# A change to a kernel

A Trainium2 kernel in Tile for eight cores. Each change is traced through the code before it is run; then its result is given, and at the end why.

## The inputs

From the reference program:

~~~python
D_MODEL = 2048
BATCH = 1
SEQ = 256
DEPTH = 2
N_MIXERS = 2
N_A_LAYERS = (DEPTH + 1) // 2
N_B_LAYERS = DEPTH // 2
SWA_HEADS = 32
SWA_KV_HEADS = 4
SWA_HEAD_DIM = D_MODEL // SWA_HEADS
SWA_GROUP = SWA_HEADS // SWA_KV_HEADS
SWA_WINDOW = 128
SWA_BLOCK = SWA_WINDOW
SWA_QKV_COLS = (SWA_HEADS + 2 * SWA_KV_HEADS) * SWA_HEAD_DIM
DIFF_HEADS = 16
DIFF_HEAD_DIM = D_MODEL // (2 * DIFF_HEADS)
DIFF_V_DIM = 2 * DIFF_HEAD_DIM
Q_BLOCK = 128
MEM_LEN = 256
X_HEADS = 4
X_HEAD_DIM = 128
X_WIDTH = X_HEADS * X_HEAD_DIM
D_FF = 5632
CONV_WIDTH = 3
RMS_EPS = 1e-6
NEG_INF = -1e30
kernel_name = "hybrid_swa_sink_diffattn_memxattn_convffn"
_drawn_inputs = setup_float32
def setup_float32(seed: int = 0) -> dict:
    key = jax.random.key(0)
    ks = iter(jax.random.split(key, 32))
    f32 = jnp.float32
    def normal(shape, scale):
        return jax.random.normal(next(ks), shape, f32) * scale
    def gain(shape):
        return 1.0 + normal(shape, 0.02)
    out_scale = (2.0 * DEPTH) ** -0.5
    return {
        "x": normal((BATCH, SEQ, D_MODEL), 1.0),
        "mem": normal((BATCH, MEM_LEN, D_MODEL), 1.0),
        "norm_mix": gain((DEPTH, D_MODEL)),
        "norm_cross": gain((DEPTH, D_MODEL)),
        "norm_mem": gain((DEPTH, D_MODEL)),
        "norm_ffn": gain((DEPTH, D_MODEL)),
        "norm_final": gain((D_MODEL,)),
        "swa_w_qkv": normal((N_A_LAYERS, D_MODEL, SWA_QKV_COLS), D_MODEL ** -0.5),
        "swa_w_o": normal((N_A_LAYERS, SWA_HEADS * SWA_HEAD_DIM, D_MODEL), (SWA_HEADS * SWA_HEAD_DIM) ** -0.5 * out_scale),
        "swa_sinks": normal((N_A_LAYERS, SWA_HEADS), 0.5),
        "diff_w_qkv": normal((N_B_LAYERS, D_MODEL, 3 * D_MODEL), D_MODEL ** -0.5),
        "diff_w_o": normal((N_B_LAYERS, DIFF_HEADS * DIFF_V_DIM, D_MODEL), (DIFF_HEADS * DIFF_V_DIM) ** -0.5 * out_scale),
        "diff_lambda_q1": normal((N_B_LAYERS, DIFF_HEAD_DIM), 0.1),
        "diff_lambda_k1": normal((N_B_LAYERS, DIFF_HEAD_DIM), 0.1),
        "diff_lambda_q2": normal((N_B_LAYERS, DIFF_HEAD_DIM), 0.1),
        "diff_lambda_k2": normal((N_B_LAYERS, DIFF_HEAD_DIM), 0.1),
        "diff_subln": gain((N_B_LAYERS, DIFF_V_DIM)),
        "x_w_q": normal((DEPTH, D_MODEL, X_WIDTH), D_MODEL ** -0.5),
        "x_w_kv": normal((DEPTH, D_MODEL, 2 * X_WIDTH), D_MODEL ** -0.5),
        "x_w_o": normal((DEPTH, X_WIDTH, D_MODEL), X_WIDTH ** -0.5 * out_scale),
        "ffn_w_up": normal((DEPTH, D_MODEL, 2 * D_FF), D_MODEL ** -0.5),
        "ffn_conv_w": normal((DEPTH, CONV_WIDTH, 2 * D_FF), CONV_WIDTH ** -0.5),
        "ffn_conv_b": normal((DEPTH, 2 * D_FF), 0.02),
        "ffn_w_down": normal((DEPTH, D_FF, D_MODEL), D_FF ** -0.5 * out_scale),
    }
def setup_float32(seed=0):
    import zlib
    import numpy as np
    out = dict(_drawn_inputs(seed))
    spreads = {}
    factors = {'norm_mix': 4.917,
     'norm_cross': 8.0,
     'norm_mem': 8.0,
     'norm_ffn': 4.617,
     'norm_final': 2.787,
     'swa_sinks': 3.119,
     'diff_lambda_q2': 8.0,
     'diff_subln': 8.0,
     'ffn_conv_b': 4.715}
    for name, (base, spread) in spreads.items():
        noise = np.random.default_rng([zlib.crc32(name.encode()), seed]).standard_normal(out[name].shape)
        drawn = base * np.exp(spread * noise) if base else spread * noise
        out[name] = __import__('jax').numpy.asarray(drawn.astype(out[name].dtype))
    for name, factor in factors.items():
        out[name] = (out[name] * factor).astype(out[name].dtype)
    return out
def setup_inputs():
    return {k: jnp.asarray(v).astype(jnp.bfloat16) for k, v in setup_float32(0).items()}
~~~

## The kernel

This version passes the check below. Parts that the changes do not touch are left out, as marked.

~~~python
import math
import numpy as np
import concourse.bass as bass
from concourse import mybir
BF = mybir.dt.bfloat16
F32 = mybir.dt.float32
F16 = mybir.dt.float16
ALU = mybir.AluOpType
ACT = mybir.ActivationFunctionType
AX = mybir.AxisListType
WB8 = 6
WB4 = 7
GROUPS = [list(range(8))]
ALL = ("core_a", "core_b", "hbm")
EPS = 1e-6
LAMBDA_INIT = 0.8 - 0.6 * math.exp(-0.3 * 1)
def input_shard_spec():
    return {
        "swa_w_o": (None, ALL, None),
        "swa_sinks": (None, ALL),
        "diff_w_o": (None, ALL, None),
        "ffn_w_down": (None, ALL, None),
    }
def _distance_tables():
    i = np.arange(128)[:, None].astype(np.float32)
    j = np.arange(128)[None, :].astype(np.float32)
    masked = np.float32(1e30)
    cur = np.where(i >= j, i - j, masked)
    swa_prev = np.where(j > i, i - j + 128, masked)
    full_prev = i - j + 128
# ... lines 31 to 34 left out
        for k in range(4):
            t[r, k] = -(2.0 ** (-8.0 * (4 * r + k + 1) / 32))
        for k in range(2):
            t[r, 4 + k] = -(2.0 ** (-8.0 * (2 * r + k + 1) / 16))
    return t
def kernel(tc, ins, outs):
    nc = tc.nc
    from contextlib import ExitStack
    with ExitStack() as es:
        _body(tc, nc, ins, outs[0], es)
def _body(tc, nc, ins, out, es):
    V, S, T, G = nc.vector, nc.scalar, nc.tensor, nc.gpsimd
    const = es.enter_context(tc.sbuf_pool(name="const", bufs=1))
    wp = es.enter_context(tc.sbuf_pool(name="wp", bufs=1))
    wk = es.enter_context(tc.sbuf_pool(name="wk", bufs=2))
# ... lines 50 to 70 stand in the diff
        nc.sync.dma_start(out=t[:], in_=src.rearrange("(a p) n -> p a n", p=128))
        return t
    def w4(src):
        shape = [128, src.shape[0] // 128, src.shape[1]]
        t = wp.tile(shape, BF, name="w4", tag="w4", bufs=WB4)
        nc.sync.dma_start(out=t[:], in_=src.rearrange("(a p) n -> p a n", p=128))
        return t
    dist_d = nc.inline_tensor(_distance_tables(), name="dist_tab")
    slope_d = nc.inline_tensor(_slope_table(), name="slope_tab")
    ident_d = nc.inline_tensor(np.eye(128, dtype=np.float32), name="ident_tab")
    identf = ctile([128, 128], F32, "identf")
    S.dma_start(out=identf[:], in_=ident_d[:, :])
    g_nat = ctile([128, 128], BF, "g_nat")
    for n, key in enumerate(("norm_mix", "norm_cross", "norm_mem", "norm_ffn")):
        S.dma_start(out=g_nat[32 * n:32 * n + 32, :], in_=ins[key][:, :].rearrange("l (a p) -> (l a) p", p=128))
    gf_nat = ctile([16, 128], BF, "gf_nat")
    S.dma_start(out=gf_nat[:], in_=ins["norm_final"][:].rearrange("(a p) -> a p", p=128))
    ident = ctile([128, 128], BF, "ident")
    V.tensor_copy(ident[:], identf[:])
    ones_d = ctile([128, 128], F32, "ones_d")
    V.memset(ones_d[:], 1.0 / 2048)
    ones_v = ctile([128, 128], BF, "ones_v")
    V.memset(ones_v[:], 1.0 / 128)
# ... lines 94 to 100 stand in the diff
    G_MIX, G_CROSS, G_MEM, G_FFN, G_FIN = 0, 2, 4, 6, 8
    wq_src = ins["swa_w_qkv"][0]
    w_q0 = w8(wq_src[:, bass.ds(pid * 256, 256)])
    w_kv0 = wp.tile([128, 16, 128], BF, name="w4", tag="w4", bufs=WB4)
    hp = pid // 2
    nc.sync.dma_start(out=w_kv0[:, :, 0:64], in_=wq_src[:, bass.ds(hp * 64 + 2048, 64)].rearrange("(a p) n -> p a n", p=128))
    nc.sync.dma_start(out=w_kv0[:, :, 64:128], in_=wq_src[:, bass.ds(hp * 64 + 2304, 64)].rearrange("(a p) n -> p a n", p=128))
    dist = ctile([128, 384], F32, "dist")
    S.dma_start(out=dist[:], in_=dist_d[:, :])
    slope = ctile([128, 8], F32, "slope")
    G.dma_start(out=slope[:], in_=slope_d[bass.ds(pidg, 1), :].partition_broadcast(128) if False else slope_d[bass.ds(pidg, 1), :].broadcast_to([128, 8]))
    sinkb16 = ctile([128, 4], BF, "sinkb16")
    G.dma_start(out=sinkb16[:], in_=ins["swa_sinks"][:, :].broadcast_to([128, 4]))
    sinkb = ctile([128, 4], F32, "sinkb")
    V.tensor_copy(sinkb[:], sinkb16[:])
# ... lines 116 to 119 left out
    lq = ctile([128, 4, 64], BF, "lq")
    for n, key in enumerate(("diff_lambda_q1", "diff_lambda_k1", "diff_lambda_q2", "diff_lambda_k2")):
        G.dma_start(out=lq[:, n, :], in_=ins[key][:, :].broadcast_to([128, 64]))
    gsub16 = ctile([128, 1], BF, "gsub16")
    G.dma_start(out=gsub16[:], in_=ins["diff_subln"][0, :].rearrange("(p o) -> p o", o=1))
    gsub = ctile([128, 1], F32, "gsub")
    lamv = ctile([128, 4], F32, "lamv")
    cw_nat = ctile([88, 128], BF, "cw_nat")
    for l in range(2):
        b0 = 44 * l
        for kind in range(2):
            base = pidg * 704 + 5632 * kind
            G.dma_start(
                out=cw_nat[b0 + 15 * kind:b0 + 15 * kind + 15, :],
                in_=ins["ffn_conv_w"][l, :, bass.ds(base, 640)].rearrange("k (c p) -> k c p", p=128),
            )
            G.dma_start(
                out=cw_nat[b0 + 30:b0 + 33, 64 * kind:64 * kind + 64],
                in_=ins["ffn_conv_w"][l, :, bass.ds(base + 640, 64)],
            )
            G.dma_start(
                out=cw_nat[b0 + 33 + 5 * kind:b0 + 38 + 5 * kind, :],
                in_=ins["ffn_conv_b"][l, bass.ds(base, 640)].rearrange("(c p) -> c p", p=128),
            )
            G.dma_start(
                out=cw_nat[b0 + 43:b0 + 44, 64 * kind:64 * kind + 64],
                in_=ins["ffn_conv_b"][l:l + 1, bass.ds(base + 640, 64)],
            )
    cw = ctile([128, 88], F32, "cw")
    ag_q = [ctile([128, 8, 256], F16, f"ag_q{X}") for X in range(2)]
    ag_f = ag_q
    a2a_o = [ctile([128, 8, 512], F16, f"a2a_o{X}") for X in range(2)]
    a2a_f = [t[:].rearrange("p r f -> p (r f)")[:, 0:2048].rearrange("p (r f) -> p r f", r=8) for t in a2a_o]
    kvall = [ctile([128, 8, 192], F32, "kvall0"), ctile([128, 8, 256], F16, "kvall1")]
    kall = [kvall[0][:, :, 0:128], kvall[1][:, :, 0:128]]
    vall = [kvall[0][:].bitcast(F16)[:, :, 256:384], kvall[1][:, :, 128:256]]
    evout = [t[:].rearrange("p r f -> p (r f)").bitcast(BF) for t in ag_q]
# ... lines 157 to 164 stand in the diff
    def gather(dst, src, pattern="R p f -> S p R f"):
        sem = cc.sems[used[0]]
        used[0] += 1
        inc = cc.remote_dma_broadcast_einops(dst, src[:], remote_sem=sem, repeat=pattern)
        cc.wait_inc(sem, inc, acquire=[dst])
    def alltoall(dst, src):
        dst = dst[:]
        sem = cc.sems[used[0]]
        used[0] += 1
        inc = cc.remote_dma_broadcast_einops(dst, src[:], remote_sem=sem, rearrange="R p S f -> S p R f")
        cc.wait_inc(sem, inc, acquire=[dst])
    h = [ctile([128, 256], F32, f"h{X}") for X in range(2)]
    def kt(t, a):
        return t[:].rearrange("p r (a t) -> p r a t", a=16)[:, :, a, :]
    def rstd_rows(t):
        junk = wk.tile([128, 2048], BF, name="junk", tag="send")
        ms = wk.tile([128, 1], F32, name="ms", tag="ms")
        S.activation(junk[:], t[:], ACT.Square, accum_out=ms[:])
        ln = wk.tile([128, 1], F32, name="lnr", tag="lnr")
        S.activation(ln[:], ms[:], ACT.Ln, bias=eps[:], scale=1.0 / 2048)
        r = wk.tile([128, 1], F32, name="rr", tag="rr")
        S.activation(r[:], ln[:], ACT.Exp, scale=-0.5)
        return r
    def split_diag(r):
        hi = wk.tile([128, 128], BF, name="dgh", tag="dgh", bufs=1)
        V.tensor_scalar(hi[:], ident[:], r[:], None, ALU.mult)
        lo = wk.tile([128, 128], BF, name="dgl", tag="dgl", bufs=1)
# ... lines 192 to 198 stand in the diff
                T.matmul(ps[:, 128 * k:128 * k + 128], t[:, 128 * a:128 * a + 128], dg[n][:], start=(n == 0), stop=(n == 1))
        return ps[:].rearrange("p (a t) -> p a t", a=4)
    def gained(dst_hi, dst_lo, ps, gi, q):
        g = gT[:, gi, 4 * q:4 * q + 4].unsqueeze(2).broadcast_to([128, 4, 128])
        if dst_lo is None:
            V.tensor_tensor(dst_hi[:, 4 * q:4 * q + 4, :], ps, g, ALU.mult)
            return
        t32 = wk.tile([128, 4, 128], F32, name="t32", tag="t32", bufs=1)
# ... lines 207 to 240 stand in the diff
            V.tensor_tensor(dst, hg[:], rb, ALU.mult)
        else:
            V.tensor_tensor(hg[:], hg[:], rb, ALU.mult)
# ... lines 244 to 261 stand in the diff
                    T.matmul(ps[:, 128 * k:128 * k + 128], lhs(j, a), rhs(j), start=(j == 0), stop=(j == nk - 1))
            d = None if split else send[:].rearrange("p s (a t) -> p a s t", a=16)[:, 4 * q:4 * q + 4]
            src = ps[:].rearrange("p (a s t) -> p a s t", a=4, s=8)
            if split:
                d, dl = [
                    send[:, :, 256 * n:256 * n + 256].rearrange("p s (a t) -> p a s t", a=16)[:, 4 * q:4 * q + 4]
                    for n in range(2)
                ]
                S.copy(d, src)
                V.tensor_tensor(dl, src, d, ALU.subtract)
            elif (q + alt) % 2 == 0:
                V.tensor_copy(d, src)
            else:
                S.copy(d, src)
        alltoall(dst, send)
    kz0 = ctile([128, 2, 256], F32, "kz0")
    v0 = ctile([128, 2, 2, 64], F16, "v0")
    kz1 = ctile([128, 2, 2, 256], F16, "kz1")
# ... lines 280 to 324 stand in the diff
        return qT
# ... lines 326 to 372 stand in the diff
        for m in range(2):
            eng = V.tensor_copy if m == 0 else S.copy
            eng(
# ... lines 376 to 388 stand in the diff
        return qT
# ... lines 390 to 445 stand in the diff
        for a in range(16):
            T.matmul(ps[:, 128:256], memT[l][:, a, :], wv[:, a, :], start=(a == 0), stop=(a == 15))
        if l == 0:
            kv = wk.tile([128, 192], F32, name="kvs0", tag="kvs", bufs=1)
            vd = kv[:].bitcast(F16)[:, 256:384]
        else:
            kv = wk.tile([128, 256], F16, name="kvs1", tag="kvs", bufs=1)
            vd = kv[:, 128:256]
        S.mul(kv[:, 0:128], ps[:, 0:128], 128.0 ** -0.5)
        S.copy(vd, ps[:, 128:256])
        gather(kvall[l][:], kv)
    qz = [[ctile([128, 4, 128], (F32, F16)[l], f"qz{l}{X}") for X in range(2)] for l in range(2)]
    for X in range(2):
        for l in range(2):
            G.memset(qz[l][X][:], 0.0)
    def cross(X, l, wq, wo):
        n = 2 - l
        if l == 0:
# ... lines 464 to 472 stand in the diff
        qd = qz[l][X][:].rearrange("p c n -> p (c n)")
        qd = bass.AP(tensor=qd.tensor, offset=qd.offset, ap=[qd.ap[0], [160, 4], [1, 16]])
        pq = ps[:, 0:128].rearrange("p (c t) -> p c t", c=4)
# ... lines 476 to 510 stand in the diff
    act5 = [ctile([128, 128], F16, f"act5_{X}") for X in range(2)]
    for X in range(2):
        G.memset(act5[X][:], 0.0)
    def ffn(X, l, wg, wu, wd):
        hn = ag_f[X]
        if X == 0:
            uu[l] = wk.tile([128, 11, 258], F16, name="uu", tag="uu", bufs=1)
            G.memset(uu[l][:, :, 0:2], 0.0)
        u = uu[l]
        off = 2 + 128 * X
        b0 = 44 * l
        ab = wk.tile([128, 11, 128], F16, name="ab", tag="ab")
        def wcol(kind, c):
            w = (wg, wu)[kind][c // 2]
            return lambda a: w[:, a, 128 * (c % 2):128 * (c % 2) + (128 if c < 5 else 64)]
        def conv(slot, ps_ap, w_of, bias):
            acc = wk.tile([128, 128], F32, name="acc", tag="acc", bufs=4)
# ... lines 528 to 530 left out
        def gate(g, n, up, dst):
            gm = wk.tile([128, 3, 128], F16, name="gm", tag="gm")
            e = wk.tile([128, 3, 128], F32, name="ge", tag="ge", bufs=1)
            p = g.shape[0]
# ... lines 535 to 539 left out
            V.tensor_tensor(dst, g, up, ALU.mult)
            V.tensor_tensor(dst, dst, gmv, ALU.mult)
        act = wk.tile([128, 5, 128], F16, name="act", tag="act")
        for c in range(6):
            ps = psum("pf")
            if c < 5:
                for kind in range(2):
                    w = wcol(kind, c)
                    for a in range(16):
                        T.matmul(ps[:, 128 * kind:128 * kind + 128], w(a), kt(hn, a), start=(a == 0), stop=(a == 15))
                S.copy(u[:, c:c + 6:5, off:off + 128], ps[:, 0:256].rearrange("p (k t) -> p k t", k=2))
                for kind in range(2):
                    conv(5 * kind + c, ps[:, 128 * kind:128 * kind + 128], lambda k, kind=kind: b0 + 15 * kind + 5 * k + c, b0 + 33 + 5 * kind + c)
            else:
                wmix = wmix_of(wg, wu)
                for a in range(16):
                    T.matmul(ps[:, 0:128], wmix(a), kt(hn, a), start=(a == 0), stop=(a == 15))
                S.copy(u[:, 10, off:off + 128], ps[:, 0:128])
                conv(10, ps[:, 0:128], lambda k: b0 + 30 + k, b0 + 43)
            if c == 2:
                gate(ab[:, 0:3, :], 3, ab[:, 5:8, :], act[:, 0:3, :])
            elif c == 4:
                gate(ab[:, 3:5, :], 2, ab[:, 8:10, :], act[:, 3:5, :])
            elif c == 5:
                up5 = wk.tile([64, 1, 128], F16, name="up5", tag="up5")
                S.copy(up5[:, 0, :], ab[64:128, 10, :])
                gate(ab[0:64, 10:11, :], 1, up5[:], act5[X][0:64].unsqueeze(1))
        project_out(
            X, lambda j, a: wd[j][:, 0, 128 * a:128 * a + 128],
            lambda j: act[:, j, :] if j < 5 else act5[X][:], 6, a2a_f[X], X, "pf",
        )
    def wmix_of(wg, wu):
        w = wg[2]
        return lambda a: w[:, a, 128:256]
    def load_ffn(l):
        src = ins["ffn_w_up"][l]
        wg, wu = [], []
        for n in range(3):
            for kind, lst in ((0, wg), (1, wu)):
                base = 5632 * kind + 256 * n
                if n < 2:
                    lst.append(w8(src[:, bass.ds(pid * 704 + base, 256)]))
                else:
                    t = wp.tile([128, 16, 256], BF, name="w8", tag="w8", bufs=WB8)
                    if kind == 0:
                        nc.sync.dma_start(out=t[:, :, 0:192], in_=src[:, bass.ds(pid * 704 + base, 192)].rearrange("(a p) n -> p a n", p=128))
                        lst.append(t)
                    else:
                        nc.sync.dma_start(out=t[:, :, 0:128], in_=src[:, bass.ds(pid * 704 + base, 128)].rearrange("(a p) n -> p a n", p=128))
                        nc.sync.dma_start(out=wg[2][:, :, 192:256], in_=src[:, bass.ds(pid * 704 + base + 128, 64)].rearrange("(a p) n -> p a n", p=128))
                        lst.append(t)
        wd = []
        for c in range(6):
            t = wp.tile([128, 1, 2048], BF, name="w4", tag="w4", bufs=WB4)
            if c < 5:
                nc.sync.dma_start(out=t[:, 0, :], in_=ins["ffn_w_down"][l, 128 * c:128 * c + 128, :])
            else:
                G.memset(t[64:128, 0, :], 0.0)
                nc.sync.dma_start(out=t[0:64, 0, :], in_=ins["ffn_w_down"][l, 640:704, :])
            wd.append(t)
        return wg, wu, wd
# ... lines 601 to 645 stand in the diff
    for k in range(2):
        V.tensor_scalar(bm1[:, k, 0:128], dist[:, 256:384], slope[:, 4 + k:5 + k], None, ALU.mult)
        V.tensor_scalar(bm1[:, k, 128:256], dist[:, 128:256], slope[:, 4 + k:5 + k], None, ALU.mult)
    V.tensor_scalar(gsub[:], gsub16[:], 1.0 - LAMBDA_INIT, None, ALU.mult)
    lp = ctile([128, 2, 64], F32, "lp")
    for n in range(2):
        V.tensor_tensor(lp[:, n, :], lq[:, 2 * n, :], lq[:, 2 * n + 1, :], ALU.mult)
    ls = ctile([128, 2], F32, "ls")
    V.tensor_reduce(ls[:], lp[:], AX.X, ALU.add)
    le = ctile([128, 2], F32, "le")
    S.activation(le[:], ls[:], ACT.Exp)
    V.memset(lamv[:], 1.0)
    for k in (1, 3):
        V.tensor_tensor(lamv[:, k:k + 1], le[:, 1:2], le[:, 0:1], ALU.subtract)
        V.tensor_scalar(lamv[:, k:k + 1], lamv[:, k:k + 1], -LAMBDA_INIT, None, ALU.add)
# ... lines 661 to 676 stand in the diff
    after_ffn(0, 1)
    after_ffn(1, 1)
~~~

## The check

Each version is built for the chip and then run in the instruction-level simulator with its race detector on. The run must end, and the outputs must be finite and agree with the reference within bounds. A version can fail by a data race, a semaphore race, a deadlock, NaN or inf, wrong values, a read of memory that it has not written, or a refusal by the build. The simulator fills memory that was never written with NaN and refuses most reads of bytes that still belong to an earlier tile. Tile gives a tile its slot at its first write; tiles of one tag take their slots in the order in which the code first writes them, while other ready work may be reordered; a deadlock over slots is found when the kernel is built. The race detector takes semaphore waits and drains, with what follows from them, as order. Queue order serves between TensorE's matmuls and transposes, except in the row-tile case below; on another engine it does not order a compute instruction's write after an earlier compute instruction's read, whatever the distance. It also counts as data races, when nothing orders them, two engines on one PSUM bank and 32-partition quadrant, reads included; two matmuls from different row tiles of one tiling mode into one bank and quadrant; and two Pool instructions in which different Q7 cores both read or both write the same 16 partitions, the cores being counted from each operand's start partition. A wait on an engine's compute instruction covers its earlier compute instructions. Most reads of SBUF or PSUM bytes last written under another tensor's name are refused, padding included.

## Change 1, to the kernel above

~~~diff
--- before.py
+++ after.py
@@ -50,21 +50,20 @@
     pp = es.enter_context(tc.psum_pool(name="pp", bufs=8))
     def ctile(shape, dt, name):
         return const.tile(shape, dt, name=name)
-    def psum(tag="ps"):
-        return pp.tile([128, 512], F32, name=tag, tag=tag, bufs={"ps": 5, "pf": 3}[tag])
+    def wt(shape, dt, name, X):
+        return wk.tile(shape, dt, name=f"{name}{X}", tag=f"{name}{X}", bufs=1)
+    def psum(tag):
+        return pp.tile([128, 512], F32, name=tag, tag=tag, bufs={"p0": 3, "p1": 3, "pf": 2}[tag])
     S.preload_act_table_set("natural_log_exp_and_others")
     pid = nc.sync.partition_id()
     pidg = nc.gpsimd.partition_id()
-    xt = []
+    xs = wp.tile([32, 2048], BF, name="xsh", tag="w4", bufs=WB4)
     for X in range(2):
-        t = wp.tile([128, 2048], BF, name="xt", tag="w4", bufs=WB4)
-        nc.sync.dma_start(out=t[:], in_=ins["x"][0, X * 128:(X + 1) * 128, :])
-        xt.append(t)
-    xs = []
-    for X in range(2):
-        t = wp.tile([16, 2048], BF, name="xsh", tag="w4", bufs=WB4)
-        nc.sync.dma_start(out=t[:], in_=ins["x"][0, bass.ds(pid * 16 + X * 128, 16), :])
-        xs.append(t)
+        nc.sync.dma_start(out=xs[16 * X:16 * X + 16, :], in_=ins["x"][0, bass.ds(pid * 16 + X * 128, 16), :])
+    mt = wp.tile([128, 2048], BF, name="mt", tag="w4", bufs=WB4)
+    nc.sync.dma_start(out=mt[:], in_=ins["mem"][0, bass.ds((pid % 2) * 128, 128), :])
+    mem_lo = wp.tile([128, 16, 128], F16, name="mlo", tag="w4", bufs=WB4)
+    hn0 = [wp.tile([128, 8, 512], F16, name=f"hn0_{X}", tag="w8", bufs=WB8) for X in range(2)]
     def w8(src):
         shape = [128, src.shape[0] // 128, src.shape[1]]
         t = wp.tile(shape, BF, name="w8", tag="w8", bufs=WB8)
@@ -94,7 +93,7 @@
     eps = ctile([128, 1], F32, "eps")
     V.memset(eps[:], EPS)
     gT = ctile([128, 9, 16], F32, "gT")
-    ps = psum()
+    ps = psum("pf")
     T.matmul(ps[:, 0:128], g_nat[:], ident[:], start=True, stop=True)
     T.matmul(ps[:, 128:144], gf_nat[:], ident[0:16, 0:16], start=True, stop=True)
     V.tensor_copy(gT[:].rearrange("p n a -> p (n a)"), ps[:, 0:144])
@@ -157,8 +156,8 @@
     cc = es.enter_context(
         tc.collective(
             replica_groups=GROUPS,
-            shared_outs=[t[:] for t in (*ag_q, *a2a_o, *kvall)],
-            sems=18,
+            shared_outs=[t[:] for t in (*hn0, *ag_q, *a2a_o, *kvall)],
+            sems=20,
         )
     )
     used = [0]
@@ -192,7 +191,7 @@
         V.scalar_tensor_tensor(lo[:], ident[:], r[:], hi[:], ALU.mult, ALU.subtract)
         return hi, lo
     def transposed_scaled(t, dg, q):
-        ps = psum()
+        ps = psum("pf")
         for k in range(4):
             a = 4 * q + k
             for n in range(2):
@@ -207,34 +206,33 @@
         V.tensor_tensor(t32[:], ps, g, ALU.mult)
         S.copy(dst_hi[:, 4 * q:4 * q + 4, :], t32[:])
         V.tensor_tensor(dst_lo[:, 4 * q:4 * q + 4, :], t32[:], dst_hi[:, 4 * q:4 * q + 4, :], ALU.subtract)
-    hn0 = [None, None]
+    def init_resid():
+        ps = psum("p0")
+        for a in range(16):
+            T.matmul(ps[:, 32 * a:32 * a + 32], xs[:, 128 * a:128 * a + 128], ident[0:32, 0:32], start=True, stop=True)
+        for X in range(2):
+            eng = V.tensor_copy if X == 0 else S.copy
+            eng(h[X][:].rearrange("p (a t) -> p a t", a=16), ps[:].rearrange("p (a x t) -> p x a t", a=16, x=2)[:, X])
     def init_half(X):
-        dg = split_diag(rstd_rows(xt[X]))
-        lo = wp.tile([128, 16, 128], F16, name="hlo", tag="w4", bufs=WB4)
-        hi = ag_q[X][:].rearrange("p r f -> p (r f)").rearrange("p (a t) -> p a t", a=16)
-        for q in range(4):
-            gained(hi, lo, transposed_scaled(xt[X], dg, q), G_MIX, q)
-        hn0[X] = (hi, lo)
-    def init_resid(X):
-        ps = psum()
-        for a in range(16):
-            T.matmul(ps[:, 16 * a:16 * a + 16], xs[X][:, 128 * a:128 * a + 128], ident[0:16, 0:16], start=True, stop=True)
-        V.tensor_copy(h[X][:], ps[:, 0:256])
+        both = wt([128, 2, 256], F16, "hnc", X)
+        hi, lo = [both[:, n].rearrange("p (a t) -> p a t", a=16) for n in range(2)]
+        norm_local(X, G_MIX, hi, lo)
+        gather(hn0[X][:], both[:].rearrange("p n f -> p (n f)"))
     def norm_local(X, gi, dst, lo=None):
-        sq = wk.tile([128, 256], F32, name="sqf", tag="ln2", bufs=1)
+        sq = wt([128, 256], F32, "ln2", X)
         S.activation(sq[:], h[X][:], ACT.Square)
-        red = wk.tile([128, 16], F32, name="red", tag="red")
+        red = wt([128, 16], F32, "red", X)
         V.tensor_reduce(red[:], sq[:].rearrange("p (a t) -> p t a", a=16), AX.X, ALU.add)
-        ps = psum()
+        ps = psum(f"p{X}")
         T.matmul(ps[:, 0:16], ones_d[:], red[:], start=True, stop=True)
-        hg = wk.tile([128, 16, 16], F32, name="hg", tag="hg", bufs=1)
+        hg = wt([128, 16, 16], F32, "hg", X)
         V.tensor_tensor(
             hg[:], h[X][:].rearrange("p (a t) -> p a t", a=16),
             gT[:, gi, :].unsqueeze(2).broadcast_to([128, 16, 16]), ALU.mult,
         )
-        ln = wk.tile([128, 16], F32, name="lnl", tag="lnl")
+        ln = wt([128, 16], F32, "lnl", X)
         S.activation(ln[:], ps[:, 0:16], ACT.Ln, bias=eps[:])
-        r = wk.tile([128, 16], F32, name="rl", tag="rl")
+        r = wt([128, 16], F32, "rl", X)
         S.activation(r[:], ln[:], ACT.Exp, scale=-0.5)
         rb = r[:].unsqueeze(1).broadcast_to([128, 16, 16])
         if lo is None:
@@ -244,18 +242,18 @@
             S.copy(dst, hg[:])
             V.tensor_tensor(lo, hg[:], dst, ALU.subtract)
     def add_received(X, buf, n=1):
-        ps = psum()
+        ps = psum(f"p{X}")
         for r in range(8):
             for k in range(n):
                 T.matmul(ps[:, 0:256], ident[:], buf[:, r, 256 * k:256 * k + 256], start=(r == 0 and k == 0), stop=(r == 7 and k == n - 1))
         V.tensor_tensor(h[X][:], h[X][:], ps[:, 0:256], ALU.add)
-    def project_out(X, lhs, rhs, nk, dst, alt, tag="ps", split=False):
+    def project_out(X, lhs, rhs, nk, dst, alt, tag=None, split=False):
         if split:
             send = wk.tile([128, 8, 512], F16, name="send8", tag="send8", bufs=1)
         else:
             send = wk.tile([128, 8, 256], F16, name="send", tag="send")
         for q in range(4):
-            ps = psum(tag)
+            ps = psum(tag or f"p{X}")
             for k in range(4):
                 a = 4 * q + k
                 for j in range(nk):
@@ -280,45 +278,45 @@
     v1 = ctile([128, 2, 256], F16, "v1")
     G.memset(kz0[:], 0.0)
     G.memset(kz1[:], 0.0)
-    def softmax_heads(sc, kn, sink):
-        mx = wk.tile([128, 4], F32, name="mx", tag="mx")
+    def softmax_heads(X, sc, kn, sink):
+        mx = wt([128, 4], F32, "mx", X)
         V.tensor_reduce(mx[:], sc, AX.X, ALU.max)
         if sink:
             V.tensor_tensor(mx[:], mx[:], sinkb[:], ALU.max)
-        nm = wk.tile([128, 4], F32, name="nm", tag="nm")
+        nm = wt([128, 4], F32, "nm", X)
         V.tensor_scalar(nm[:], mx[:], -1.0, None, ALU.mult)
-        P = wk.tile([128, 4, 256], F16, name="P", tag="P")
-        sums = wk.tile([128, 4], F32, name="sums", tag="sums")
+        P = wt([128, 4, kn], F16, "P", X)
+        sums = wt([128, 4], F32, "sums", X)
         for k in range(4):
             S.activation(P[:, k, 0:kn], sc[:, k, :], ACT.Exp, bias=nm[:, k:k + 1], accum_out=sums[:, k:k + 1])
         if sink:
-            se = wk.tile([128, 4], F32, name="se", tag="se")
+            se = wt([128, 4], F32, "se", X)
             V.tensor_tensor(se[:], sinkb[:], nm[:], ALU.add)
             S.activation(se[:], se[:], ACT.Exp)
             V.tensor_tensor(sums[:], sums[:], se[:], ALU.add)
-        r = wk.tile([128, 4], F32, name="rs", tag="rs")
+        r = wt([128, 4], F32, "rs", X)
         V.reciprocal(r[:], sums[:])
         return P, r
-    def diags(r):
-        D = wk.tile([128, 4, 128], F16, name="D", tag="D", bufs=1)
+    def diags(X, r):
+        D = wt([128, 4, 128], F16, "D", X)
         for k in range(4):
             V.tensor_scalar(D[:, k, :], ident[:], r[:, k:k + 1], None, ALU.mult)
         return D
     def qkv0(X):
-        hn = hn0[X]
-        ps = psum()
+        hn = [hn0[X][:, :, 256 * n:256 * n + 256].rearrange("p r (a t) -> p a r t", a=16) for n in range(2)]
+        ps = psum(f"p{X}")
         for j in range(3):
             for a in range(16):
                 for n in range(2):
                     w = w_q0[:, a, 128 * j:128 * j + 128] if j < 2 else w_kv0[:, a, :]
-                    T.matmul(ps[:, 128 * j:128 * j + 128], w, hn[n][:, a, :], start=(a == 0 and n == 0), stop=(a == 15 and n == 1))
-        qT = wk.tile([128, 2, 128], F32, name="qT0", tag="qT0")
+                    T.matmul(ps[:, 128 * j:128 * j + 128], w, hn[n][:, a], start=(a == 0 and n == 0), stop=(a == 15 and n == 1))
+        qT = wt([128, 2, 128], F32, "qT0", X)
         S.mul(qT[:].rearrange("p j t -> p (j t)"), ps[:, 0:256], 0.125)
         V.tensor_copy(kz0[0:64, 0, 128 * X:128 * X + 128], ps[0:64, 256:384])
         V.tensor_copy(kz0[64:128, 1, 128 * X:128 * X + 128], ps[0:64, 256:384])
-        kvT = wk.tile([128, 128], F32, name="kvT", tag="kvT", bufs=1)
+        kvT = wt([128, 128], F32, "kvT", X)
         S.copy(kvT[:], ps[:, 256:384])
-        ps = psum()
+        ps = psum(f"p{X}")
         T.matmul(ps[:, 0:128], kvT[:], identf[:], start=True, stop=True)
         S.copy(v0[:, X, 0, :], ps[:, 64:128])
         V.tensor_tensor(v0[:, X, 1, :], ps[:, 64:128], v0[:, X, 0, :], ALU.subtract)
@@ -326,47 +324,47 @@
     def attn0(X, qT, wo):
         kn = 128 * (X + 1)
         lo = 128 * (1 - X)
-        sc = wk.tile([128, 4, 256], F32, name="sc", tag="sc", bufs=1)
-        for j in range(2):
-            ps = psum()
+        sc = wt([128, 4, kn], F32, "sc", X)
+        for j in range(2):
+            ps = psum(f"p{X}")
             for i in range(2):
                 T.matmul(ps[:, kn * i:kn * i + kn], qT[:, j, :], kz0[:, i, 0:kn], start=True, stop=True)
             V.tensor_tensor(
                 sc[:, 2 * j:2 * j + 2, 0:kn], ps[:, 0:2 * kn].rearrange("p (i k) -> p i k", i=2),
                 bm0[:, 2 * j:2 * j + 2, lo:256], ALU.add,
             )
-        P, r = softmax_heads(sc[:, :, 0:kn], kn, True)
-        PT = wk.tile([128, 2, 4, 128], F16, name="PT", tag="PT")
+        P, r = softmax_heads(X, sc[:, :, 0:kn], kn, True)
+        PT = wt([128, X + 1, 4, 128], F16, "PT", X)
         for b in range(X + 1):
-            ps = psum()
+            ps = psum(f"p{X}")
             for k in range(4):
                 T.matmul(ps[:, 128 * k:128 * k + 128], P[:, k, 128 * b:128 * b + 128], ident[:], start=True, stop=True)
             eng = V.tensor_copy if b == 0 else S.copy
             eng(PT[:, b].rearrange("p k t -> p (k t)"), ps[:])
-        ps = psum()
+        ps = psum(f"p{X}")
         for k in range(4):
             for b in range(X + 1):
                 for n in range(2):
                     T.matmul(ps[:, 64 * k:64 * k + 64], PT[:, b, k, :], v0[:, b, n, :], start=(b == 0 and n == 0), stop=(b == X and n == 1))
-        o = wk.tile([128, 4, 64], F32, name="o32", tag="o32", bufs=1)
+        o = wt([128, 4, 64], F32, "o32", X)
         V.tensor_tensor(o[:], ps[:, 0:256].rearrange("p (k c) -> p k c", k=4), r[:].unsqueeze(2).broadcast_to([128, 4, 64]), ALU.mult)
-        ps = psum()
+        ps = psum(f"p{X}")
         of = o[:].rearrange("p k c -> p (k c)")
         for j in range(2):
             T.matmul(ps[:, 128 * j:128 * j + 128], of[:, 128 * j:128 * j + 128], identf[:], start=True, stop=True)
-        oT = wk.tile([128, 4, 128], F16, name="oT0", tag="oT0", bufs=1)
+        oT = wt([128, 4, 128], F16, "oT0", X)
         S.copy(oT[:, 0:2].rearrange("p j t -> p (j t)"), ps[:, 0:256])
         V.tensor_tensor(oT[:, 2:4].rearrange("p j t -> p (j t)"), ps[:, 0:256], oT[:, 0:2].rearrange("p j t -> p (j t)"), ALU.subtract)
         project_out(X, lambda j, a: wo[j % 2][:, 0, 128 * a:128 * a + 128], lambda j: oT[:, j, :], 4, a2a_o[X], X, split=True)
     def qkv1(X, wq, wkk, wv):
         hn = ag_q[X]
-        qT = wk.tile([128, 2, 128], F16, name="qT", tag="qT")
-        ps = psum()
+        qT = wt([128, 2, 128], F16, "qT", X)
+        ps = psum(f"p{X}")
         for j in range(2):
             for a in range(16):
                 T.matmul(ps[:, 128 * j:128 * j + 128], wq[:, a, 128 * j:128 * j + 128], kt(hn, a), start=(a == 0), stop=(a == 15))
         S.mul(qT[:].rearrange("p j t -> p (j t)"), ps[:, 0:256], 0.125)
-        ps = psum()
+        ps = psum(f"p{X}")
         for j in range(2):
             for a in range(16):
                 T.matmul(ps[:, 128 * j:128 * j + 128], wkk[:, a, 128 * j:128 * j + 128], kt(hn, a), start=(a == 0), stop=(a == 15))
@@ -376,13 +374,13 @@
                 kz1[64 * m:64 * m + 64, :, m, 128 * X:128 * X + 128],
                 ps[64 * m:64 * m + 64, 0:256].rearrange("p (j t) -> p j t", j=2),
             )
-        ps = psum()
+        ps = psum(f"p{X}")
         for j in range(2):
             for a in range(16):
                 T.matmul(ps[:, 128 * j:128 * j + 128], wv[:, a, 128 * j:128 * j + 128], kt(hn, a), start=(a == 0), stop=(a == 15))
-        vT = wk.tile([128, 256], F16, name="vT", tag="vT")
+        vT = wt([128, 256], F16, "vT", X)
         S.copy(vT[:], ps[:, 0:256])
-        ps = psum()
+        ps = psum(f"p{X}")
         for j in range(2):
             T.matmul(ps[:, 128 * j:128 * j + 128], vT[:, 128 * j:128 * j + 128], ident[:], start=True, stop=True)
         V.tensor_copy(v1[:, X, :], ps[:, 0:256])
@@ -390,56 +388,51 @@
     def attn1(X, qT, wo):
         kn = 128 * (X + 1)
         lo = 128 * (1 - X)
-        sc = wk.tile([128, 4, 256], F32, name="sc", tag="sc", bufs=1)
-        for j in range(2):
-            ps = psum()
+        sc = wt([128, 4, kn], F32, "sc", X)
+        for j in range(2):
+            ps = psum(f"p{X}")
             for m in range(2):
                 T.matmul(ps[:, kn * m:kn * m + kn], qT[:, j, :], kz1[:, j, m, 0:kn], start=True, stop=True)
             V.tensor_tensor(
                 sc[:, 2 * j:2 * j + 2, 0:kn], ps[:, 0:2 * kn].rearrange("p (i k) -> p i k", i=2),
                 bm1[:, j, lo:256].unsqueeze(1).broadcast_to([128, 2, kn]), ALU.add,
             )
-        P, r = softmax_heads(sc[:, :, 0:kn], kn, False)
+        P, r = softmax_heads(X, sc[:, :, 0:kn], kn, False)
         V.tensor_tensor(r[:], r[:], lamv[:], ALU.mult)
-        D = diags(r)
-        AT = wk.tile([128, 2, 4, 128], F16, name="PT", tag="PT")
+        D = diags(X, r)
+        AT = wt([128, X + 1, 4, 128], F16, "PT", X)
         for b in range(X + 1):
-            ps = psum()
+            ps = psum(f"p{X}")
             for j in range(2):
                 for m in range(2):
                     T.matmul(ps[:, 128 * j:128 * j + 128], P[:, 2 * j + m, 128 * b:128 * b + 128], D[:, 2 * j + m, :], start=(m == 0), stop=(m == 1))
             eng = V.tensor_copy if b == 0 else S.copy
             eng(AT[:, b, 0:2].rearrange("p k t -> p (k t)"), ps[:, 0:256])
-        po = psum()
+        po = psum(f"p{X}")
         for j in range(2):
             for b in range(X + 1):
                 T.matmul(po[:, 128 * j:128 * j + 128], v1[:, b, 128 * j:128 * j + 128], AT[:, b, j, :], start=(b == 0), stop=(b == X))
-        sq = wk.tile([128, 256], BF, name="sq", tag="sq", bufs=1)
+        sq = wt([128, 256], BF, "sq", X)
         S.activation(sq[:], po[:, 0:256], ACT.Square)
-        pn = psum()
+        pn = psum(f"p{X}")
         T.matmul(pn[:, 0:256], ones_v[:], sq[:], start=True, stop=True)
-        ln = wk.tile([128, 256], F32, name="ln2", tag="ln2", bufs=1)
+        ln = wt([128, 256], F32, "ln2", X)
         S.activation(ln[:], pn[:, 0:256], ACT.Ln, bias=eps[:])
         S.activation(ln[:], ln[:], ACT.Exp, scale=-0.5)
-        oT = wk.tile([128, 2, 128], F16, name="oT", tag="oT")
+        oT = wt([128, 2, 128], F16, "oT", X)
         V.scalar_tensor_tensor(oT[:].rearrange("p j t -> p (j t)"), po[:, 0:256], gsub[:], ln[:], ALU.mult, ALU.mult)
         project_out(X, lambda j, a: wo[j][:, 0, 128 * a:128 * a + 128], lambda j: oT[:, j, :], 2, a2a_f[X], X)
-    mt = wp.tile([128, 2048], BF, name="mt", tag="w4", bufs=WB4)
-    def mem_prepare():
-        nc.sync.dma_start(out=mt[:], in_=ins["mem"][0, bass.ds((pid % 2) * 128, 128), :])
-    memT2 = wk.tile([128, 2, 16, 128], F16, name="memT2", tag="uu", bufs=1)
+    memT2 = wt([128, 2, 16, 128], F16, "uu", X)
     memT = [memT2[:, l] for l in range(2)]
     def mem_norm():
         dg = split_diag(rstd_rows(mt))
-        lo = wk.tile([128, 16, 128], F16, name="mlo", tag="send8", bufs=1)
         for q in range(4):
             ps = transposed_scaled(mt, dg, q)
-            gained(memT[0], lo, ps, G_MEM, q)
+            gained(memT[0], mem_lo, ps, G_MEM, q)
             gained(memT[1], None, ps, G_MEM + 1, q)
-        return lo
-    def mem_kv(l, wkk, wv, lo):
-        parts = [memT[l], lo][:2 - l]
-        ps = psum()
+    def mem_kv(l, wkk, wv):
+        parts = [memT[l], mem_lo][:2 - l]
+        ps = psum("pf")
         for a in range(16):
             for n, m in enumerate(parts):
                 T.matmul(ps[:, 0:128], wkk[:, a, :], m[:, a, :], start=(a == 0 and n == 0), stop=(a == 15 and n == 1 - l))
@@ -464,9 +457,9 @@
             add_received(X, a2a_o[X], 2)
         else:
             add_received(X, a2a_f[X])
-        hn = wk.tile([128, 16, 32], F16, name="hnc", tag="hnc")
+        hn = wt([128, 16, 32], F16, "hnc", X)
         norm_local(X, G_CROSS + l, hn[:, :, 0:16], hn[:, :, 16:32] if l == 0 else None)
-        ps = psum()
+        ps = psum(f"p{X}")
         for c in range(4):
             for a in range(16):
                 T.matmul(ps[:, 32 * c:32 * c + 16 * n], wq[a // 8][:, a % 8, 128 * c:128 * c + 128], hn[:, a, 0:16 * n], start=(a == 0), stop=(a == 15))
@@ -476,35 +469,35 @@
         V.tensor_copy(qd, pq[:, :, 0:16])
         if l == 0:
             V.tensor_tensor(qd, qd, pq[:, :, 16:32], ALU.add)
-        ps = psum()
+        ps = psum(f"p{X}")
         for c in range(4):
             T.matmul(ps[:, 0:256], qz[l][X][:, c, :], kall[l][:, 2 * c:2 * c + 2, :], start=(c == 0), stop=(c == 3))
-        mx = wk.tile([128, 1], F32, name="cmx", tag="cmx")
+        mx = wt([128, 1], F32, "cmx", X)
         V.tensor_reduce(mx[:], ps[:, 0:256], AX.X, ALU.max, negate=True)
-        P = wk.tile([128, 256], F16, name="cP", tag="cP")
-        sm = wk.tile([128, 1], F32, name="csm", tag="csm")
+        P = wt([128, 256], F16, "cP", X)
+        sm = wt([128, 1], F32, "csm", X)
         S.activation(P[:], ps[:, 0:256], ACT.Exp, bias=mx[:], accum_out=sm[:])
-        r = wk.tile([128, 1], F32, name="crs", tag="crs")
+        r = wt([128, 1], F32, "crs", X)
         V.reciprocal(r[:], sm[:])
-        D = wk.tile([128, 128], F16, name="cD", tag="cD")
+        D = wt([128, 128], F16, "cD", X)
         V.tensor_scalar(D[:], ident[:], r[:], None, ALU.mult)
-        ps = psum()
+        ps = psum(f"p{X}")
         for b in range(2):
             T.matmul(ps[:, 128 * b:128 * b + 128], P[:, 128 * b:128 * b + 128], D[:], start=True, stop=True)
-        PT = wk.tile([128, 2, 128], F16, name="cPT", tag="cPT")
+        PT = wt([128, 2, 128], F16, "cPT", X)
         V.tensor_copy(PT[:].rearrange("p b t -> p (b t)"), ps[:, 0:256])
-        ps = psum()
+        ps = psum(f"p{X}")
         for c in range(4):
             for b in range(2):
                 T.matmul(ps[:, 16 * c:16 * c + 16], vall[l][:, 2 * c + b, :], PT[:, b, 32 * c:32 * c + 16], start=(b == 0), stop=(b == 1))
-        oT = wk.tile([128, 4, 16], F16, name="coT", tag="coT")
+        oT = wt([128, 4, 16], F16, "coT", X)
         S.copy(oT[:].rearrange("p c t -> p (c t)"), ps[:, 0:64])
-        ps = psum()
+        ps = psum(f"p{X}")
         for a in range(16):
             for c in range(4):
                 T.matmul(ps[:, 16 * a:16 * a + 16], wo[c][:, 0, 128 * a:128 * a + 128], oT[:, c, :], start=(c == 0), stop=(c == 3))
         V.tensor_tensor(h[X][:], h[X][:], ps[:, 0:256], ALU.add)
-        mine = wk.tile([128, 256], F16, name="mine", tag="mine")
+        mine = wt([128, 256], F16, "mine", X)
         norm_local(X, G_FFN + l, mine[:].rearrange("p (a t) -> p a t", a=16))
         gather(ag_f[X][:], mine)
     uu = [None, None]
@@ -601,45 +594,47 @@
     def after_ffn(X, l):
         add_received(X, a2a_f[X])
         if l == 0:
-            mine = wk.tile([128, 256], F16, name="mine", tag="mine")
+            mine = wt([128, 256], F16, "mine", X)
             norm_local(X, G_MIX + 1, mine[:].rearrange("p (a t) -> p a t", a=16))
             gather(ag_q[X][:], mine)
         else:
-            y = wk.tile([128, 16, 16], F16, name="y", tag="y")
+            y = wt([128, 16, 16], F16, "y", X)
             norm_local(X, G_FIN, y[:])
             ys = wk.tile([16, 2048], BF, name="ys", tag="send")
             for q in range(4):
-                ps = psum()
+                ps = psum(f"p{X}")
                 for k in range(4):
                     T.matmul(ps[0:16, 128 * k:128 * k + 128], y[:, 4 * q + k, :], ident[:], start=True, stop=True)
                 eng = V.tensor_copy if q % 2 == 0 else S.copy
                 eng(ys[:, 512 * q:512 * q + 512], ps[0:16, :])
             gather(evout[X], ys, "R p f -> S (R p) f")
             nc.sync.dma_start(out=out[0, 128 * X:128 * X + 128, :], in_=evout[X])
+    def load_xkv(l):
+        return [w4(ins["x_w_kv"][l, :, bass.ds(hp * 128 + 512 * n, 128)]) for n in range(2)]
+    def load_xq(l):
+        return [w8(ins["x_w_q"][l, 1024 * n:1024 * n + 1024, :]) for n in range(2)]
+    def load_xo(l):
+        return [w4(ins["x_w_o"][l, 128 * c:128 * c + 128, :]) for c in range(4)]
+    init_resid()
     init_half(0)
+    init_half(1)
+    wkv0 = load_xkv(0)
+    w_o0 = [w4(ins["swa_w_o"][0, 128 * j:128 * j + 128, :]) for j in range(2)]
+    w_xq0 = load_xq(0)
+    w_xo0 = load_xo(0)
+    wkv1 = load_xkv(1)
+    mem_norm()
     qT_a = qkv0(0)
-    init_half(1)
-    w_o0 = [w4(ins["swa_w_o"][0, 128 * j:128 * j + 128, :]) for j in range(2)]
-    mem_prepare()
-    wkv = []
-    for l in range(2):
-        wkv.append([w4(ins["x_w_kv"][l, :, bass.ds(hp * 128 + 512 * n, 128)]) for n in range(2)])
-        if l == 0:
-            w_xq0 = [w8(ins["x_w_q"][0, 1024 * n:1024 * n + 1024, :]) for n in range(2)]
-            w_xo0 = [w4(ins["x_w_o"][0, 128 * c:128 * c + 128, :]) for c in range(4)]
-    init_resid(0)
-    init_resid(1)
     attn0(0, qT_a, w_o0)
     qT_b = qkv0(1)
-    mem_lo = mem_norm()
-    mem_kv(0, *wkv[0], mem_lo)
-    mem_kv(1, *wkv[1], mem_lo)
+    mem_kv(0, *wkv0)
     attn0(1, qT_b, w_o0)
-    ps = psum()
+    cross(0, 0, w_xq0, w_xo0)
+    mem_kv(1, *wkv1)
+    ps = psum("pf")
     T.matmul(ps[:, 0:88], cw_nat[:], ident[0:88, 0:88], start=True, stop=True)
     V.tensor_copy(cw[:], ps[:, 0:88])
     ffn0_w = load_ffn(0)
-    cross(0, 0, w_xq0, w_xo0)
     cross(1, 0, w_xq0, w_xo0)
     ffn(0, 0, *ffn0_w)
     ffn(1, 0, *ffn0_w)
@@ -661,16 +656,16 @@
     wd_src = ins["diff_w_qkv"][0]
     w1 = [w8(wd_src[:, bass.ds(pid * 256 + 2048 * n, 256)]) for n in range(3)]
     w_o1 = [w4(ins["diff_w_o"][0, 128 * j:128 * j + 128, :]) for j in range(2)]
-    w_xq1 = [w8(ins["x_w_q"][1, 1024 * n:1024 * n + 1024, :]) for n in range(2)]
-    w_xo1 = [w4(ins["x_w_o"][1, 128 * c:128 * c + 128, :]) for c in range(4)]
+    w_xq1 = load_xq(1)
+    w_xo1 = load_xo(1)
+    ffn1_w = load_ffn(1)
     after_ffn(0, 0)
     qT_a = qkv1(0, *w1)
     attn1(0, qT_a, w_o1)
-    ffn1_w = load_ffn(1)
-    cross(0, 1, w_xq1, w_xo1)
     after_ffn(1, 0)
     qT_b = qkv1(1, *w1)
     attn1(1, qT_b, w_o1)
+    cross(0, 1, w_xq1, w_xo1)
     cross(1, 1, w_xq1, w_xo1)
     ffn(0, 1, *ffn1_w)
     ffn(1, 1, *ffn1_w)
~~~

### Trace

1. Hunks in diff order.
   - a: adds `wt`, with tags `name0`/`name1` and `bufs=1`. PSUM tags become p0 3, p1 3, pf 2. `xs` is one tile; `mt`, `mem_lo` (tag w4) and `hn0` (tag w8) are declared early.
   - b: the gain transpose uses "pf".
   - c: `shared_outs` gains `hn0`; sems go from 18 to 20.
   - d: `init_resid`, `init_half` and `norm_local` are rewritten and the first norm is gathered.
   - e: `add_received` and `project_out` use per-half PSUM tags.
   - f: softmax, qkv and attn tiles become per-half.
   - g: `memT2 = wt(..., "uu", X)`; `lo` becomes `mem_lo`.
   - h: `cross` and `after_ffn` get per-half tags.
   - i: the weight loads and the call order move.

2. PSUM. Each tile is 512 F32, one 2 KiB bank. 3+3+2 = 8 banks, as many as before (5+3). In attn1, `po` stays live while `pn` is taken, both on p{X}; after `pn`, `project_out` takes two more in turn. With three banks, `po` is freed by the `scalar_tensor_tensor`, which does not wait on `project_out`. That closes.

3. `init_resid`. `xs` is [32, 2048], filled by DMAs into rows 0:16 and 16:32. Each matmul writes `ps[:, 32*a:32*a+32]`; a=15 ends at column 512, one bank. The view `(a x t)` with x=2, t=16 picks half X. Could V and S collide on that one bank? Both read it, and the Trainium skill's PSUM page counts two different engines reading one bank and quadrant as a collision. They are two engines on one Tile tensor, though, and Tile serializes same-bank pairs within a tensor, so this closes.

4. The first gather. `both` is [128,2,256]: hi in columns 0:256, lo in 256:512, each as (a t) with t=16. The destination is [128,8,512], and `qkv0` takes `[:, :, 256n:256n+256]` as `p a r t`, so token = 16r+t, matching `x[pid*16 + X*128]`. Rank order agrees. Semaphores: init 2; kv gathers 2; per layer and half one o-alltoall, one cross gather, one ffn alltoall and one after-ffn gather, 4·2·2 = 16. The total is 20, equal to `sems=20`.

5. Slots of w8. First writes: `w_q0`, hn0_0, hn0_1, w_xq0 ×2 (five of six), then ffn weights. Can a peer's write reach hn0 while another tile holds the slot? Its slots have no earlier occupant, and the next tile there comes after `qkv0`, which reads after `cc.wait_inc` for all ranks. No overlap on that side.

6. Slots of w4, seven of them, by first write:
   - `xs`, `mt`, `w_kv0`, wkv0 a and b, w_o0 a and b. All seven are taken.
   - w_xo0[0] takes the slot of `xs` after `init_resid`.
   - w_xo0[1] takes that of `w_kv0` after `qkv0(1)`.
   - w_xo0[2] and [3] take the w_o0 slots after `attn0(1, ...)`.
   - Holders are now `mt`, wkv0 a and b, and w_xo0 ×4.
   - wkv1 a and b come next, and only then `mem_lo`, first written in `mem_norm()`. The early `wp.tile` call reserves nothing.

7. Can any holder leave before `mem_lo` is written? wkv0 is read by `mem_kv(0)`, which reads `mem_lo`. w_xo0 is read by `cross`, which needs `kall[0]` from `mem_kv(0)`. `mt` is read by four transposes; in q=0 the subtract into `mem_lo` stalls, so `t32` (`bufs=1`) is not freed. The q=1 PSUM tile then stays, and q=3 finds no pf bank. Even if `mt` did leave, that gives one slot, while wkv1 a, wkv1 b and `mem_lo` need three. This cycle holds on every schedule: a deadlock if scheduling is reached.

8. Name `X` at `memT2 = wt([128, 2, 16, 128], F16, "uu", X)`. At body level X is 1, left by the loops. The tag becomes "uu1", while `ffn` still uses tag "uu". Formerly both shared one 8192-byte slot; now 8192 + 5676. Does it all still fit? Bytes per partition follow.

9. wp: w4 7·4096 = 28672; w8 6·8192 = 49152. Sum 77824.

10. wk after the change:
    - send 8192, send8 8192, uu 5676, uu1 8192: 30252.
    - ab 5632, acc 2048, gm 1536, ge 1536, act 2560, up5 512: 13824.
    - t32 2048, dgh and dgl 512, kvs 768: 3328.
    - ln2 2048, hg 2048, hnc 2048, P 1024+2048, sc 2048+4096, PT 1024+2048: 18432.
    - qT0 2048, kvT 1024, o32 2048, oT0 2048, D 2048, sq 1024: 10240.
    - qT, vT, oT 1024 each; cP 1024, cD 512, cPT 1024, coT 256, mine 1024, y 1024: 7936.
    - Sum 84012, plus roughly 0.6 KB of small statistics.

11. const:
    - tables and norms (identf, g_nat, gf_nat, ident, ones_d, ones_v, gT): 2624.
    - dist, slope, lq, lp, cw, cw_nat: 3200.
    - ag_q 8192, a2a_o 16384, kvall 10240: 34816.
    - h 2048, kz0 2048, v0 512, kz1 2048, v1 1024, act5 512, qz 6144: 14336.
    - Sum 54976. `bm0` and `bm1` are declared in lines left out; their uses imply about 6144 more if F32.

12. Total printed: 77824 + 84012 + 54976 = 216812, before bm and small tiles. With them it is about 223.5 KB. The Trainium skill's SBUF page gives 224 KiB active less a 16 KiB descriptor scratch, about 208 KiB = 212992 usable. The printed tiles alone exceed that by 3820 bytes.

13. Does the same sum contradict the passing version? The deltas are uu1 split +5676, sc +2048, ln2 +1024, hg +1024, o32 +1024, oT0 +1024, D +1024, kvT +512, sq +512, P −1024, PT −1024: +11820. The earlier total is then about 211.7 KB, just under 212992. The passing kernel fits with little spare, and growth of 11.8 KB does not. The sum is consistent with both.

14. Remaining places. `wkv` order and `mem_kv` arguments match. `load_ffn(1)` is moved ahead of `after_ffn(0, 0)`; its w4 tiles follow w_xo1 and wait on `attn1` and `cross` readers that do not need ffn1 weights. The `sc` and `P` shapes with `kn` match their slices. No further fault there.

15. Weighing. Two build-time failures stand. The pools need more SBUF than is usable, mainly from the split "uu" tag and the doubled tiles. Behind that, w4 slots form a cycle through `mem_lo`. Pool sizes follow from tags, shapes, dtypes and `bufs`, while the cycle shows only as slots are handed out, so lack of space should be met first. If the usable space were larger than 208 KiB, the deadlock would be the failure. The forecast is a refusal for space.

Verdict before the run: the build refuses it (chance of passing: 4 in 100).

### Result

The version was refused by the build.

~~~text
ValueError: Not enough space for pool "wk" with 83.125 kb per partition, max_allocated=0 in MemoryType.SB. There was 71.90625 kb per partition left
Pool allocated at kernel.py:63
~~~

## Trying a fix

Step 12 found it: wk needs 83.125 KB, 71.90625 KB remain, 11488 bytes short. Rejoining step 8's "uu" tags saves 5676; sending `send8` (8192) through the sixth w8 slot suffices while keeping per-half tiles. Step 6's cycle needs `mem_lo` written before the later w4 loads.

~~~diff
--- before.py
+++ after.py
@@ -250,5 +250,5 @@
     def project_out(X, lhs, rhs, nk, dst, alt, tag=None, split=False):
         if split:
-            send = wk.tile([128, 8, 512], F16, name="send8", tag="send8", bufs=1)
+            send = wp.tile([128, 8, 512], F16, name="send8", tag="w8", bufs=WB8)
         else:
             send = wk.tile([128, 8, 256], F16, name="send", tag="send")
@@ -423,5 +423,5 @@
         V.scalar_tensor_tensor(oT[:].rearrange("p j t -> p (j t)"), po[:, 0:256], gsub[:], ln[:], ALU.mult, ALU.mult)
         project_out(X, lambda j, a: wo[j][:, 0, 128 * a:128 * a + 128], lambda j: oT[:, j, :], 2, a2a_f[X], X)
-    memT2 = wt([128, 2, 16, 128], F16, "uu", X)
+    memT2 = wk.tile([128, 2, 16, 128], F16, name="memT2", tag="uu", bufs=1)
     memT = [memT2[:, l] for l in range(2)]
     def mem_norm():
@@ -619,4 +619,5 @@
     init_half(0)
     init_half(1)
+    mem_norm()
     wkv0 = load_xkv(0)
     w_o0 = [w4(ins["swa_w_o"][0, 128 * j:128 * j + 128, :]) for j in range(2)]
@@ -624,5 +625,4 @@
     w_xo0 = load_xo(0)
     wkv1 = load_xkv(1)
-    mem_norm()
     qT_a = qkv0(0)
     attn0(0, qT_a, w_o0)
~~~

The patch frees 13868 bytes against 11488 missing. `send8` fits a w8 slot exactly and precedes the ffn loads. With `mem_norm` early, `mem_lo` takes the fourth w4 slot, and `mem_kv(0)` frees three slots without needing `w_xo0`. The risk is `hn0` as a shared destination in a rotating pool, or another slot cycle hidden so far; a pass is more likely than not. Chance of passing: 72 in 100.

The patched version passed the check.

The run confirms that the patched version builds and passes; it was not run on a chip. The patch cures the fault for the check. With 32-byte padding, "saves 5676" is 5696 and "frees 13868 bytes" is 13888, leaving 2400 spare. Moving `send8` alone would free 8192 bytes, short of 11488, so it suffices only together with the rejoined tag. No run tested the `mem_norm()` move alone. The patch gives up the separate `memT2` slot, so `uu` again waits for `mem_kv(1)`, and `send8` now competes with the weights for w8 slots.

## Why change 1 failed

The rule comes from the message: a pool must fit in what the earlier pools leave. Before the change one buffer served both halves for `sc`, `ln2`, `hg`, `o32`, `oT0`, `D`, `kvT` and `sq`, and `memT2` shared tag "uu" with `uu`; the same padded count gives 73280 bytes for wk, 352 under the limit. The change added 11840. For the w4 order the rule is that a tile takes its slot at its first write, so the early `wp.tile` call protected nothing.

On a chip. The build refuses this version, so no program exists and nothing reaches a chip.

The trace in hindsight. Steps 8 to 13 decided it. The 84012, 54976, 77824 and +11820 sums all recount. Step 12's "about 223.5 KB" is low: if about 208 KiB is the budget, the message implies about 61,400 for `const` and about 224,300 in total. The step omitted 516 bytes of padding in wk and 256 of constants: eight small printed tiles at 32 each (`eps`, `sinkb16`, `sinkb`, `gsub16`, `gsub`, `lamv`, `ls`, `le`). Step 13's "about 211.7 KB" should likewise be about 212,500. Step 11's `bm0` and `bm1` size rested on left-out lines; the message is consistent with it. Step 2 miscounts `project_out`: it takes four PSUM tiles in turn, one for each `q`, not two; its conclusion stands, since the patched version keeps the same PSUM tags.

The w4 cycle of steps 6 and 7 was not run, since the refusal for space came first. It is likely real. The patched version breaks it by calling `mem_norm()` before the later w4 loads; its pass fits that reading but does not prove it.

To carry over. When shared or rotating tiles get a tag per half, add up the pool's padded bytes before and after, and look for a renamed tag (here "uu" to "uu1") that ends an old sharing.
